# A change to a kernel

A Trainium2 kernel in Tile for eight cores. Each change is traced through the code before it is run; then its result is given, and at the end why.

## The inputs

From the reference program:

~~~python
D_MODEL = 2048
BATCH = 1
SEQ = 512
DEPTH = 1
EPS = 1e-6
MLA_HEADS = 8
QK_NOPE_DIM = 128
QK_ROPE_DIM = 64
V_HEAD_DIM = 128
QK_HEAD_DIM = QK_NOPE_DIM + QK_ROPE_DIM
Q_LORA_RANK = 512
KV_LORA_RANK = 512
MLA_WIDTH = MLA_HEADS * V_HEAD_DIM
CONV_GROUPS = 8
CONV_GROUP_DIM = 128
CONV_WIDTH = CONV_GROUPS * CONV_GROUP_DIM
MIX_WIDTH = MLA_WIDTH + CONV_WIDTH
CONV_KERNEL = 3
ROPE_THETA = 10000.0
Q_BLOCK = 128
IN_SPLITS = (Q_LORA_RANK, KV_LORA_RANK, QK_ROPE_DIM, CONV_WIDTH, CONV_WIDTH, CONV_WIDTH)
IN_WIDTH = sum(IN_SPLITS)
D_FF = 5632
kernel_name = "hymba_mla_shortconv_convffn_encoder_block"
_first_inputs = setup_float32
_narrow_inputs = setup_float32
~~~

The reference program's inputs, by name, type and shape, before any split over the cores:

~~~text
x: bfloat16 [1, 512, 2048]
attn_norm_g: bfloat16 [1, 2048]
w_in: bfloat16 [1, 2048, 4160]
q_a_norm_g: bfloat16 [1, 512]
kv_a_norm_g: bfloat16 [1, 512]
w_q_b: bfloat16 [1, 512, 1536]
w_kv_b: bfloat16 [1, 512, 2048]
sc_conv_w: bfloat16 [1, 3, 1024]
out_norm_attn_g: bfloat16 [1, 1024]
out_norm_conv_g: bfloat16 [1, 1024]
w_o: bfloat16 [1, 2048, 2048]
ffn_norm_g: bfloat16 [1, 2048]
w_ffn_up: bfloat16 [1, 2048, 11264]
ffn_conv_w: bfloat16 [1, 3, 11264]
ffn_conv_b: bfloat16 [1, 11264]
w_ffn_down: bfloat16 [1, 5632, 2048]
final_norm_g: bfloat16 [2048]
~~~

## The kernel

This version passes the check below.

~~~python
import math
import ml_dtypes
import numpy as np
from concourse import bass, mybir
BF = mybir.dt.bfloat16
F32 = mybir.dt.float32
HF = mybir.dt.float16
ACTF = mybir.ActivationFunctionType
OP = mybir.AluOpType
AX = mybir.AxisListType
PE = mybir.EngineType.PE
SP = mybir.EngineType.SP
EPS = 1e-6
S8 = ("core_a", "core_b", "hbm")
GROUPS = [list(range(8))]
NT = 4
def input_shard_spec():
    return {
        "x": (None, S8, None),
        "w_q_b": (None, None, S8),
        "w_kv_b": (None, None, S8),
        "sc_conv_w": (None, None, S8),
        "out_norm_attn_g": (None, S8),
        "out_norm_conv_g": (None, S8),
        "w_o": (None, None, S8),
        "ffn_norm_g": (None, S8),
        "w_ffn_down": (None, None, S8),
        "final_norm_g": (S8,),
    }
def _tables():
    pos = np.arange(512, dtype=np.float32)
    inv = (1.0 / (10000.0 ** (np.arange(0, 64, 2, dtype=np.float32) / 64))).astype(np.float32)
    ang = pos[None, :] * inv[:, None]
    cos, sin = np.cos(ang), np.sin(ang)
    rope = np.concatenate([cos, cos, -sin, sin], axis=0)
    eye = np.eye(128, dtype=np.float32)
    dup = np.zeros((128, 128), np.float32)
    for k in range(128):
        dup[k, k % 64] = 1.0
        dup[k, k % 64 + 64] = 1.0
    return np.concatenate([eye, dup], axis=1).astype(ml_dtypes.bfloat16), rope.astype(np.float16)
def kernel(tc, ins, outs):
    nc = tc.nc
    out = outs[0]
    V, A, G, T = nc.vector, nc.scalar, nc.gpsimd, nc.tensor
    x = ins["x"]
    w_in = ins["w_in"]
    def dep(later, earlier):
        tc.add_manual_dep(
            later.ins,
            earlier.ins.name,
            mybir.DependencyInfo(mybir.DependencyClass.Sync, mybir.DependencyReason.DATA),
            reason="load order",
        )
    from contextlib import ExitStack
    with ExitStack() as es:
        cp = es.enter_context(tc.sbuf_pool(name="cp", bufs=1))
        ps = es.enter_context(tc.psum_pool(name="ps", bufs=1))
        es.enter_context(tc.manual_schedule(engines={PE, SP, mybir.EngineType.Activation, mybir.EngineType.DVE, mybir.EngineType.Pool}))
        def acc(name, dt=F32, n=512):
            return ps.tile([128, n], dt, name=name, tag="acc", bufs=6)
        def small(name, shape, dt=F32):
            return ps.tile(shape, dt, name=name, tag="small", bufs=2)
        tabb = cp.tile([128, 256], BF, name="tabb")
        eye = tabb[:, 0:128]
        dup = tabb[:, 128:256]
        ropet = cp.tile([128, 512], HF, name="ropet")
        rope = ropet[:]
        onesb = cp.tile([128, 128], BF, name="onesb")
        mhalf = cp.tile([128, 8], F32, name="mhalf")
        garow = cp.tile([16, 128], BF, name="garow", tag="garow")
        lrow = cp.tile([8, 128], BF, name="lrow")
        urow = cp.tile([8, 704], BF, name="urow")
        ga = cp.tile([128, 16], F32, name="ga")
        vec = cp.tile([128, 7], F32, name="vec")
        lvec = cp.tile([128, 8], F32, name="lvec")
        uvec = cp.tile([128, 48], F32, name="uvec")
        wo = cp.tile([128, 16, 256], BF, name="wo")
        UC = (256, 448)
        ug = [cp.tile([128, 16, c], BF, name=f"ug{i}") for i, c in enumerate(UC)]
        uv = [cp.tile([128, 16, c], BF, name=f"uv{i}") for i, c in enumerate(UC)]
        wd = cp.tile([128, 5, 8, 256], BF, name="wd")
        wdh = cp.tile([128, 4, 256], BF, name="wdh")
        gfin = cp.tile([128, 256], BF, name="gfin")
        r3 = [cp.tile([128, 8, 2, 260], BF, name=f"r3{h}") for h in range(2)]
        x2 = cp.tile([128, NT, 256], F32, name="x2")
        r2b = cp.tile([128, 512], F32, name="r2b")
        p1 = tc.sbuf_pool(name="p1", bufs=1)
        q1 = p1.__enter__()
        xT = [q1.tile([128, 8, 256], BF, name=f"xT{i}") for i in range(4)]
        rC = q1.tile([128, 8, 66], BF, name="rC")
        xra = q1.tile([64, 8, 256], BF, name="xra")
        xr = q1.tile([128, NT, 256], BF, name="xr")
        xo2 = q1.tile([64, 2048], BF, name="xo2")
        wg = [q1.tile([128, 16, 128], BF, name=f"wg{i}") for i in range(2)]
        wq = q1.tile([128, 4, 256], BF, name="wq")
        wkv = q1.tile([128, 4, 256], BF, name="wkv")
        payx = [q1.tile([128, 256], BF, name=f"payx{i}") for i in range(4)]
        payc = q1.tile([128, 66], BF, name="payc")
        pay1 = q1.tile([128, 512], HF, name="pay1")
        r1 = q1.tile([128, 8, 512], HF, name="r1")
        pays = q1.tile([128, 16], BF, name="pays")
        rs = q1.tile([128, 8, 16], BF, name="rs")
        payk = q1.tile([128, 64], HF, name="payk")
        rk = q1.tile([128, 8, 64], HF, name="rk")
        payy = [q1.tile([128, 264], BF, name=f"payy{h}") for h in range(2)]
        ry = [q1.tile([128, 8, 264], BF, name=f"ry{h}") for h in range(2)]
        payo = [q1.tile([128, 264], BF, name=f"payo{h}") for h in range(2)]
        ro = [q1.tile([128, 8, 264], BF, name=f"ro{h}") for h in range(2)]
        pay3 = [q1.tile([128, 260], BF, name=f"pay3{t}") for t in range(NT)]
        rx2 = q1.tile([128, 512], F32, name="rx2")
        rx4 = q1.tile([128, NT], F32, name="rx4")
        rx4s = q1.tile([128, NT], F32, name="rx4s")
        gcol = q1.tile([128, 1], F32, name="gcol")
        ropeo = q1.tile([128, 64], F32, name="ropeo")
        roperx = q1.tile([128, 64], F32, name="roperx")
        csq = q1.tile([128, 512], BF, name="csq", tag="csq")
        qa_ = q1
        xo = qa_.tile([128, 1024], BF, name="xo", tag="xo")
        wc = qa_.tile([128, 16, 128], BF, name="wc", tag="wc")
        wkr = qa_.tile([128, 16, 128], BF, name="wkr", tag="wkr")
        sqj = qa_.tile([128, 1024], BF, name="sqj", tag="sqj")
        tab_np, rope_np = _tables()
        tab_d = nc.inline_tensor(tab_np, name="tabs")
        rope_d = nc.inline_tensor(rope_np, name="ropes")
        spid = nc.sync.partition_id()
        A.dma_start(out=xo[:], in_=x[0].rearrange("t (h c) -> h t c", h=2))
        A.dma_start(out=tabb[:], in_=tab_d[:, :])
        A.dma_start(out=garow[:], in_=ins["attn_norm_g"][0].rearrange("(k p) -> k p", p=128))
        gpid = nc.gpsimd.partition_id()
        def win(off, k0=0, k1=16):
            return w_in[0, k0 * 128:k1 * 128, bass.ds(spid * 128 + off, 128)].rearrange("(k p) c -> p k c", p=128)
        nc.sync.dma_start(out=wc[:], in_=win(0))
        A.dma_start(out=lrow[0:4, :], in_=ins["q_a_norm_g"][0].rearrange("(k p) -> k p", p=128))
        A.dma_start(out=lrow[4:8, :], in_=ins["kv_a_norm_g"][0].rearrange("(k p) -> k p", p=128))
        cw = ins["ffn_conv_w"][0].rearrange("t (h c) -> h t c", h=2)
        cb = ins["ffn_conv_b"][0].rearrange("(h c) -> h c", h=2)
        for h in range(2):
            nc.sync.dma_start(out=urow[3 * h:3 * h + 3, :], in_=cw[h, :, bass.ds(spid * 704, 704)])
        nc.sync.dma_start(out=urow[6:8, :], in_=cb[:, bass.ds(spid * 704, 704)])
        V.memset(onesb[:], 1.0)
        V.memset(mhalf[:], -0.5)
        shared = xT + [rC, r1, rs, rk, ry[0], ry[1], ro[0], ro[1], r3[0], r3[1], xra]
        cc = es.enter_context(ExitStack())
        c1 = cc.enter_context(tc.collective(replica_groups=GROUPS, shared_outs=[b[:] for b in shared], sems=19))
        def hilo(dst, src, n, eps=0.0):
            V.tensor_scalar(dst[:, 0:n], src, eps, None, OP.add)
            return V.scalar_tensor_tensor(dst[:, n:2 * n], src, eps, dst[:, 0:n], OP.add, OP.subtract)
        def words(pay, c0, n, senders):
            w = pay[:, c0:c0 + 4 * n].bitcast(F32)
            V.memset(w[:, n:2 * n], EPS / senders)
            return w[:, 0:n]
        wy = [words(payy[h], 256, 2, 8) for h in range(2)]
        wo_ = [words(payo[h], 256, 2, 8) for h in range(2)]
        ws = words(pays, 0, 4, 4)
        w3 = [words(pay3[t], 256, 1, 8) for t in range(NT)]
        def sumr(dst, rcv, n):
            V.tensor_reduce(dst, rcv.bitcast(F32).rearrange("p r (s t) -> p t r s", s=2), AX.XY, OP.add)
        def bcast(coll, i, dst, src, pat):
            dst, src = dst[:], src[:]
            if src.dtype == BF:
                dst, src = dst.bitcast(F32), src.bitcast(F32)
            inc = coll.remote_dma_broadcast_einops(dst, src, remote_sem=coll.sems[i], repeat=pat)
            coll.wait_inc(coll.sems[i], inc, acquire=[dst])
            return coll.last_trigger
        P2 = "R p f -> S p R f"
        def rsqrt(dst, src):
            G.tensor_tensor(dst, src, mhalf[0:src.shape[0], 0:src.shape[-1]], OP.pow)
        def bc(name, r, dst, pool):
            hl = pool.tile([128, 2 * NT], BF, name=f"hl_{name}")
            hilo(hl[:], r, NT)
            for t in range(NT):
                for s in range(2):
                    T.matmul(dst[:, t * 128:(t + 1) * 128], hl[:, s * NT + t:s * NT + t + 1].to_broadcast([128, 128]), eye,
                             start=(s == 0), stop=(s == 1))
        def warm(n):
            pw = small("pw", [128, 256])
            for i in range(n):
                T.matmul(pw[:], onesb[:], onesb[:].unsqueeze(1).to_broadcast([128, 2, 128]), start=True, stop=True,
                         skip_group_check=True)
        warm(13)
        pg = small("pg", [128, 16], BF)
        T.transpose(pg[:], garow[:], eye[0:16, 0:16])
        V.tensor_copy(ga[:], pg[:])
        for i in range(4):
            pt = acc(f"pt{i}", BF, 256)
            for b in range(2):
                kk = i * 2 + b
                T.transpose(pt[:, b * 128:(b + 1) * 128], xo[:, kk * 128:(kk + 1) * 128], eye)
            V.tensor_tensor(
                payx[i][:].rearrange("p (b h t) -> p b h t", h=2, b=2),
                pt[:].rearrange("p (b h t) -> p b h t", b=2, h=2),
                ga[:].rearrange("p (h b) -> p b h", h=2)[:, i * 2:i * 2 + 2, :].unsqueeze(3).to_broadcast([128, 2, 2, 64]),
                OP.mult,
            )
            if i < 3:
                bcast(c1, (10, 11, 13)[i], xT[i], payx[i], P2)
            else:
                for b in range(2):
                    bs = slice(b * 128, b * 128 + 128)
                    bcast(c1, (14, 18)[b], xT[i][:, :, bs], payx[i][:, bs], P2)
        vrow = cp.tile([7, 128], BF, name="vrow", tag="garow")
        nc.sync.dma_start(out=vrow[0:1, :], in_=ins["out_norm_attn_g"][:, :])
        nc.sync.dma_start(out=vrow[1:2, :], in_=ins["out_norm_conv_g"][:, :])
        nc.sync.dma_start(out=vrow[2:4, :], in_=ins["ffn_norm_g"][0].rearrange("(k p) -> k p", p=128))
        nc.sync.dma_start(out=vrow[4:7, :], in_=ins["sc_conv_w"][0])
        warm(10)
        def xk(k):
            h, b = divmod(k, 8)
            c0 = (b % 2 * 2 + h) * 64
            return xT[b // 2][:, :, c0:c0 + 64]
        KORD = [0, 1, 8, 9, 2, 3, 10, 11, 4, 5, 12, 13, 6, 14, 7, 15]
        pc = [acc(f"pc{h}", F32, 256) for h in range(2)]
        def c_mm(n, h):
            k = KORD[n]
            T.matmul(pc[h][:], wc[:, k, :], xk(k)[:, 4 * h:4 * h + 4, :], start=(n == 0), stop=(n == 15))
        ssx = q1.tile([128, 1], F32, name="ssx")
        A.activation(sqj[:], xo[:], ACTF.Square, scale=2048 ** -0.5, accum_out=ssx[:])
        sxh = q1.tile([128, 2], BF, name="sxh")
        hilo(sxh[:], ssx[:], 1, EPS / 2)
        pss = small("pss", [128, 1])
        for s in range(2):
            T.matmul(pss[:], dup, sxh[:, s:s + 1], start=(s == 0), stop=(s == 1))
        warm(4)
        mse = q1.tile([128, 1], F32, name="mse")
        V.tensor_copy(mse[:], pss[:])
        rxo = q1.tile([128, 1], F32, name="rxo")
        rsqrt(rxo[:], mse[:])
        V.tensor_copy(payc[:, 64:65], rxo[:])
        V.tensor_copy(payc[:, 65:66], rxo[:])
        for n in range(4):
            for h in range(2):
                c_mm(n, h)
        prx = small("prx", [128, 64])
        T.matmul(prx[:], payc[0:64, 64:65].to_broadcast([64, 128]), eye[0:64, 0:64], start=True, stop=True)
        lastx = V.tensor_copy(payc[:, 0:64], prx[:])
        bcast(c1, 0, rC, payc, P2)
        d = nc.sync.dma_start(out=wkv[:], in_=ins["w_kv_b"][0].rearrange("(k p) c -> p k c", p=128))
        dep(d, lastx)
        nc.sync.dma_start(out=ropet[:], in_=rope_d[:, :])
        rxb = rC[:, :, 0:64]
        pl = small("pl", [128, 8], BF)
        T.transpose(pl[:], lrow[:], eye[0:8, 0:8])
        V.tensor_copy(lvec[:], pl[:])
        G.tensor_copy(gcol[:], lvec[:, bass.ds(gpid, 1)])
        goa, goc, gf = vec[:, 0:1], vec[:, 1:2], vec[:, 2:4]
        scw = vec[:, 4:7]
        for hh in range(2):
            V.tensor_copy(rx4[64 * hh:64 * hh + 64, :], rC[64 * hh:64 * hh + 64, hh:8:2, 64])
        V.tensor_tensor(rx4s[:], rx4[:], rx4[:], OP.mult)
        for n in range(4, 14):
            for h in range(2):
                c_mm(n, h)
        for h in range(2):
            for n in range(14, 16):
                c_mm(n, h)
        for h in range(2):
            hs = slice(256 * h, 256 * h + 256)
            lastc = V.scalar_tensor_tensor(
                pay1[:, hs].rearrange("p (r t) -> p r t", r=4), pc[h][:].rearrange("p (r t) -> p r t", r=4), gcol[:],
                rxb[:, 4 * h:4 * h + 4, :], OP.mult, OP.mult)
            bcast(c1, (1, 15)[h], r1[:, :, hs], pay1[:, hs], P2)
            A.activation(csq[:, hs], pc[h][:], ACTF.Square)
        d = nc.sync.dma_start(out=wkr[:, :, 0:64], in_=w_in[0, :, 1024:1088].rearrange("(k p) c -> p k c", p=128))
        dep(d, lastc)
        pcs = small("pcs", [128, NT])
        for t in range(NT):
            T.matmul(pcs[:, t:t + 1], csq[:, t * 128:(t + 1) * 128], onesb[:, 0:1], start=True, stop=True)
        lasts = V.scalar_tensor_tensor(ws, pcs[:], 1.0 / 512, rx4s[:], OP.mult, OP.mult)
        bcast(c1, 2, rs, pays, P2)
        d = nc.sync.dma_start(out=wq[:, :, 0:192], in_=ins["w_q_b"][0].rearrange("(k p) c -> p k c", p=128))
        dep(d, lasts)
        nc.sync.dma_start(out=xo2[:], in_=x[0, :, :])
        nc.sync.dma_start(out=wg[0][:, 0:8, :], in_=win(1088 + 1024, 0, 8))
        pv = small("pv", [128, 7], BF)
        T.transpose(pv[:], vrow[:], eye[0:7, 0:7])
        V.tensor_copy(vec[:], pv[:])
        pz = {}
        def conv_mm(i, n0=0, n1=16):
            if i not in pz:
                pz[i] = acc(f"pz{i}")
            for n in range(n0, n1):
                k = n
                T.matmul(pz[i][:], wg[i][:, k, :], xk(k), start=(n == 0), stop=(n == 15))
        qb = q1
        qn = qb.tile([128, 512], HF, name="qn", tag="qn")
        qa = qb.tile([128, 512], HF, name="qa")
        kn = qb.tile([128, 512], HF, name="kn")
        vv = qb.tile([128, NT, 128], BF, name="vv")
        ssq = qb.tile([128, 2, NT], F32, name="ssq")
        ssq8 = ssq[:].rearrange("p a b -> p (a b)")
        rqk = qb.tile([128, 2, NT], F32, name="rqk")
        rqs = qb.tile([128, NT], F32, name="rqs")
        rkv = rqk[:, 1, :]
        pkn = acc("pkn")
        pvv = acc("pvv")
        for h in range(2):
            hs = slice(256 * h, 256 * h + 256)
            for k in range(4):
                T.matmul(pkn[:, hs], wkv[:, k, 0:128], r1[:, 4 + k, hs], start=(k == 0), stop=(k == 3))
            for t in (2 * h, 2 * h + 1):
                for k in range(4):
                    T.matmul(pvv[:, t * 128:(t + 1) * 128], r1[:, 4 + k, t * 128:(t + 1) * 128], wkv[:, k, 128:256],
                             start=(k == 0), stop=(k == 3))
        G.tensor_copy(ropeo[:], ropet[:, bass.ds(gpid * 64, 64)])
        V.tensor_tensor(roperx[:], ropeo[:], payc[:, 0:64], OP.mult)
        def q_stat(i):
            sumr(ssq[:, i, :], rs[:, 4 * i:4 * i + 4, :], NT)
            rsqrt(rqk[:, i, :], ssq[:, i, :])
        q_stat(1)
        V.tensor_copy(wkr[:, :, 64:96], wkr[:, :, 32:64])
        V.tensor_copy(wkr[:, :, 96:128], wkr[:, :, 0:32])
        pk = small("pk", [128, 64])
        for k in range(16):
            h, b = divmod(k, 8)
            c0 = (b % 2 * 2 + h) * 64
            T.matmul(pk[:], wkr[:, k, :], payx[b // 2][:, c0:c0 + 64], start=(k == 0), stop=(k == 15))
        prkv = acc("prkv")
        bc("rkv", rkv, prkv, qb)
        kro = q1.tile([128, 64], HF, name="kro")
        V.tensor_tensor(kro[:], pk[:], roperx[:], OP.mult)
        pk2 = small("pk2", [128, 64])
        T.matmul(pk2[:], dup, kro[:], start=True, stop=True)
        lastk = V.tensor_copy(payk[:], pk2[:])
        bcast(c1, 3, rk, payk, P2)
        q_stat(0)
        rkvb = qb.tile([128, 512], F32, name="rkvb", tag="rkvb")
        A.copy(rkvb[:], prkv[:])
        pqn = acc("pqn")
        for k in range(4):
            T.matmul(pqn[:], wq[:, k, 0:128], r1[:, k, :], start=(k == 0), stop=(k == 3))
        A.copy(qn[:], pqn[:])
        V.tensor_copy(wq[:, :, 192:224], wq[:, :, 160:192])
        V.tensor_copy(wq[:, :, 224:256], wq[:, :, 128:160])
        V.tensor_tensor(kn[:], pkn[:], rkvb[:], OP.mult)
        pqa = acc("pqa")
        for k in range(4):
            T.matmul(pqa[:], wq[:, k, 128:256], r1[:, k, :], start=(k == 0), stop=(k == 3))
        V.tensor_scalar(rqs[:], rqk[:, 0, :], 1.0 / math.sqrt(192.0), None, OP.mult)
        for h in range(2):
            hs = slice(256 * h, 256 * h + 256)
            V.tensor_tensor(qa[:, hs], pqa[:, hs], rope[:, hs], OP.mult)
        for t in range(NT):
            A.activation(vv[:, t, :], pvv[:, t * 128:(t + 1) * 128], ACTF.Copy, scale=rkv[:, t:t + 1])
        G.tensor_tensor(rx2[:].rearrange("p (r t) -> p r t", r=8), rxb, rxb, OP.mult)
        inc = c1.remote_dma_broadcast_einops(xra[:], xo2[:], remote_sem=c1.sems[12], rearrange="R p (S c) -> S p R c")
        c1.wait_inc(c1.sems[12], inc, acquire=[xra[:]])
        w_up = ins["w_ffn_up"]
        def wup(base, c0, n):
            return w_up[0, :, bass.ds(spid * 704 + base + c0, n)].rearrange("(k p) c -> p k c", p=128)
        d = nc.sync.dma_start(out=wg[0][:, 8:16, :], in_=win(1088 + 1024, 8, 16))
        dep(d, lastk)
        nc.sync.dma_start(out=wg[1][:], in_=win(1088 + 2048))
        wg.append(q1.tile([128, 16, 128], BF, name="wg2", tag="wc"))
        nc.sync.dma_start(out=wg[2][:], in_=win(1088))
        nc.sync.dma_start(out=wo[:], in_=ins["w_o"][0].rearrange("(k p) c -> p k c", p=128))
        nc.sync.dma_start(out=ug[0][:], in_=wup(0, 0, 256))
        mx = qb.tile([128, NT], F32, name="mx")
        nb = qb.tile([128, NT], F32, name="nb")
        sm = qb.tile([128, NT], F32, name="sm")
        ri = qb.tile([128, NT], F32, name="ri")
        pr = [qb.tile([128, 512], BF, name=f"pr{t}") for t in range(NT)]
        pT = qb.tile([128, NT, 512], BF, name="pT", tag="wkr")
        def soft_a(t):
            ss = acc(f"ss{t}")
            c = slice(t * 128, (t + 1) * 128)
            T.matmul(ss[:], qn[:, c], kn[:], start=True, stop=False)
            T.matmul(ss[:], qa[:, c], rk[:].rearrange("p r c -> p (r c)"), start=False, stop=True)
            V.tensor_reduce(mx[:, t:t + 1], ss[:], AX.X, OP.max)
            V.scalar_tensor_tensor(nb[:, t:t + 1], mx[:, t:t + 1], -1.0, rqs[:, t:t + 1], OP.mult, OP.mult)
            A.activation(pr[t][:], ss[:], ACTF.Exp, bias=nb[:, t:t + 1], scale=rqs[:, t:t + 1],
                         accum_out=sm[:, t:t + 1])
        def soft_b(t):
            V.reciprocal(ri[:, t:t + 1], sm[:, t:t + 1])
            V.tensor_scalar(pr[t][:], pr[t][:], ri[:, t:t + 1], None, OP.mult)
        conv_mm(0, 0, 3)
        soft_a(0)
        soft_a(1)
        soft_b(0)
        soft_a(2)
        soft_b(1)
        soft_a(3)
        soft_b(2)
        soft_b(3)
        zs0 = qb.tile([128, 512], F32, name="zs0", tag="rkvb")
        tp = qb.tile([128, 514], BF, name="tp")
        cu = qb.tile([128, 512], F32, name="cu")
        osq = qb.tile([128, 512], BF, name="osq")
        def pv_t(t):
            pp = acc("pp", BF, 512)
            for k in range(NT):
                T.transpose(pp[:, k * 128:(k + 1) * 128], pr[t][:, k * 128:(k + 1) * 128], eye)
            A.copy(pT[:, :, t * 128:(t + 1) * 128], pp[:].rearrange("p (k c) -> p k c", k=NT))
        def pv_a(h):
            po = acc("po", F32, 256)
            hs = slice(h * 256, (h + 1) * 256)
            for k in range(NT):
                T.matmul(po[:], vv[:, k, :], pT[:, k, hs], start=(k == 0), stop=(k == NT - 1))
            A.activation(osq[:, hs], po[:], ACTF.Square, scale=1024 ** -0.5)
            V.tensor_scalar(payo[h][:, 0:256], po[:], goa, None, OP.mult)
        def pv_b(h):
            pos = small("pos", [128, 2])
            for j in range(2):
                t = 2 * h + j
                T.matmul(pos[:, j:j + 1], osq[:, t * 128:(t + 1) * 128], onesb[:, 0:1], start=True, stop=True)
            last = V.tensor_copy(wo_[h], pos[:])
            bcast(c1, 4 + h, ro[h], payo[h], P2)
            return last
        conv_mm(0, 3, 16)
        V.tensor_tensor(zs0[:], pz[0][:], rx2[:], OP.mult)
        pv_t(0)
        pv_t(1)
        conv_mm(1, 0, 4)
        pv_a(0)
        pv_t(2)
        pv_t(3)
        conv_mm(1, 4, 8)
        lasto = pv_b(0)
        pv_a(1)
        conv_mm(1, 8, 12)
        pv_b(1)
        conv_mm(1, 12, 16)
        V.memset(tp[:, 0:1], 0.0)
        V.memset(tp[:, 513:514], 0.0)
        V.tensor_tensor(tp[:, 1:513], pz[1][:], zs0[:], OP.mult)
        for h in range(2):
            c0 = 256 * h
            A.mul(cu[:, c0:c0 + 256], tp[:, 1 + c0:257 + c0], scw[:, 1:2])
        def conv_cu(h):
            c0 = 256 * h
            cuh = cu[:, c0:c0 + 256]
            V.scalar_tensor_tensor(cuh, tp[:, c0:c0 + 256], scw[:, 0:1], cuh, OP.mult, OP.add)
            V.scalar_tensor_tensor(cuh, tp[:, 2 + c0:258 + c0], scw[:, 2:3], cuh, OP.mult, OP.add)
        conv_cu(0)
        pz2 = [acc(f"pz2{h}", F32, 256) for h in range(2)]
        def gate_b(h, n0=0, n1=16):
            for n in range(n0, n1):
                k = n
                T.matmul(pz2[h][:], wg[2][:, k, :], xk(k)[:, 4 * h:4 * h + 4, :], start=(n == 0), stop=(n == 15))
        gate_b(0)
        for hh in range(2):
            G.tensor_copy(xr[64 * hh:64 * hh + 64, :, :], xra[:, hh:8:2, :])
        yv = qb.tile([128, 512], BF, name="yv", tag="csq")
        ysq = qb.tile([128, 512], BF, name="ysq", tag="qn")
        def y_a(h):
            hs = slice(h * 256, (h + 1) * 256)
            V.tensor_tensor(yv[:, hs], pz2[h][:], cu[:, hs], OP.mult)
            A.activation(ysq[:, hs], yv[:, hs], ACTF.Square, scale=1024 ** -0.5)
            V.tensor_scalar(payy[h][:, 0:256], yv[:, hs], goc, None, OP.mult)
        def y_b(h):
            pys = small("pys", [128, 2])
            for j in range(2):
                t = 2 * h + j
                T.matmul(pys[:, j:j + 1], ysq[:, t * 128:(t + 1) * 128], onesb[:, 0:1], start=True, stop=True)
            last = V.tensor_tensor(wy[h], pys[:], rx4s[:, 2 * h:2 * h + 2], OP.mult)
            bcast(c1, 6 + h, ry[h], payy[h], P2)
            return last
        ra = qb.tile([128, NT], F32, name="ra")
        rc = qb.tile([128, NT], F32, name="rc")
        def stat(dst, sums_ap, tag):
            nn = sums_ap.shape[2] // 4
            tmp = qb.tile([128, nn], F32, name=f"st_{tag}")
            sumr(tmp[:], sums_ap, nn)
            rsqrt(dst, tmp[:])
        xc = qb.tile([128, NT, 256], F32, name="xc")
        x2h = qb.tile([128, NT, 256], BF, name="x2h", tag="sqj")
        pat, pcv = {}, {}
        def attn_stat(h):
            stat(ra[:, 2 * h:2 * h + 2], ro[h][:, :, 256:264], f"ra{h}")
        def conv_stat(h):
            stat(rc[:, 2 * h:2 * h + 2], ry[h][:, :, 256:264], f"rc{h}")
        def conv_stat_b(h):
            V.tensor_tensor(rc[:, 2 * h:2 * h + 2], rc[:, 2 * h:2 * h + 2], rx4[:, 2 * h:2 * h + 2], OP.mult)
        def attn_mm(t):
            h, j = divmod(t, 2)
            pat[t] = acc(f"pat{t}", F32, 256)
            for k in range(8):
                T.matmul(pat[t][:], ro[h][:, k, j * 128:(j + 1) * 128], wo[:, k, :], start=(k == 0), stop=(k == 7))
        def attn_ev(t):
            V.scalar_tensor_tensor(xc[:, t, :], pat[t][:], ra[:, t:t + 1], xr[:, t, :], OP.mult, OP.add)
        def conv_mm2(t):
            h, j = divmod(t, 2)
            pcv[t] = acc(f"pcv{t}", F32, 256)
            for k in range(8):
                T.matmul(pcv[t][:], ry[h][:, k, j * 128:(j + 1) * 128], wo[:, 8 + k, :], start=(k == 0), stop=(k == 7))
        def conv_ev2(t):
            V.scalar_tensor_tensor(x2h[:, t, :], pcv[t][:], rc[:, t:t + 1], xc[:, t, :], OP.mult, OP.add)
            return A.activation(yv[:, 0:256], x2h[:, t, :], ACTF.Square, scale=2048 ** -0.5, accum_out=w3[t])
        def conv_wo(t):
            conv_mm2(t)
            conv_ev2(t)
        p2 = {}
        def x2_tr(t):
            p2[t] = acc(f"p2{t}", BF, 256)
            for f in range(2):
                T.transpose(p2[t][:, f * 128:f * 128 + 128], x2h[:, t, f * 128:(f + 1) * 128], eye)
        def x2_send(t):
            last = V.tensor_tensor(pay3[t][:, 0:256].rearrange("p (f c) -> p f c", f=2), p2[t][:].rearrange("p (f c) -> p f c", f=2),
                            gf.unsqueeze(2).to_broadcast([128, 2, 128]), OP.mult)
            h, j = divmod(t, 2)
            bcast(c1, (8, 9, 16, 17)[t], r3[h][:, :, j, :], pay3[t], P2)
            return last
        def x2_fp(t):
            V.scalar_tensor_tensor(x2[:, t, :], pcv[t][:], rc[:, t:t + 1], xc[:, t, :], OP.mult, OP.add)
        w_dn = ins["w_ffn_down"]
        def load_wd(j):
            return nc.sync.dma_start(
                out=wd[:, j, :, :],
                in_=w_dn[0].rearrange("(r q) c -> q r c", q=704)[j * 128:(j + 1) * 128])
        y_a(0)
        conv_cu(1)
        gate_b(1)
        y_b(0)
        y_a(1)
        attn_stat(0)
        attn_mm(0)
        y_b(1)
        attn_stat(1)
        attn_mm(1)
        attn_ev(0)
        attn_ev(1)
        conv_mm2(0)
        conv_stat(0)
        conv_stat_b(0)
        conv_ev2(0)
        conv_mm2(1)
        x2_tr(0)
        conv_stat(1)
        conv_ev2(1)
        x2_send(0)
        attn_mm(2)
        x2_tr(1)
        x2_send(1)
        conv_stat_b(1)
        attn_ev(2)
        x2_fp(0)
        attn_mm(3)
        conv_mm2(2)
        x2_fp(1)
        attn_ev(3)
        conv_ev2(2)
        conv_mm2(3)
        x2_tr(2)
        conv_ev2(3)
        last2 = x2_send(2)
        x2_fp(2)
        x2_fp(3)
        r2 = cp.tile([128, NT], F32, name="r2")
        r2hl = cp.tile([128, 8], BF, name="r2hl")
        pr2 = acc("pr2")
        def r2_stat(h):
            h2 = slice(2 * h, 2 * h + 2)
            tmp = cp.tile([128, 2], F32, name=f"st_r2{h}")
            V.tensor_reduce(tmp[:], r3[h][:, :, :, 256:260].bitcast(F32).rearrange("p r j s -> p j r s"), AX.XY, OP.add)
            rsqrt(r2[:, h2], tmp[:])
            hilo(r2hl[:, 4 * h:4 * h + 4], r2[:, h2], 2)
        def r2_bc(h):
            for j in range(2):
                t = 2 * h + j
                for s in range(2):
                    c = 4 * h + 2 * s + j
                    T.matmul(pr2[:, t * 128:(t + 1) * 128], r2hl[:, c:c + 1].to_broadcast([128, 128]), eye,
                             start=(s == 0), stop=(s == 1))
            A.copy(r2b[:, h * 256:(h + 1) * 256], pr2[:, h * 256:(h + 1) * 256])
        pus = {}
        def up_mm(j, gate, halves=(0, 1), ks=range(16)):
            if (j, gate) not in pus:
                pus[(j, gate)] = acc(f"pu{j}{int(gate)}")
            pu_ = pus[(j, gate)]
            if j < 5:
                w = (ug if gate else uv)[0 if j < 2 else 1]
                c0 = (j if j < 2 else j - 2) * 128
            else:
                w, c0 = wmix, 0
            for h in halves:
                for k in ks:
                    T.matmul(pu_[:, h * 256:(h + 1) * 256], w[:, k, c0:c0 + 128], r3[h][:, k // 2, :, (k % 2) * 128:(k % 2) * 128 + 128],
                             start=(k == 0), stop=(k == 15))
            return pu_
        up_mm(0, True, (0,), range(0, 8))
        x2_tr(3)
        last3 = x2_send(3)
        pu = small("pu", [128, 48], BF)
        for j in range(5):
            T.transpose(pu[:, 8 * j:8 * j + 8], urow[:, j * 128:(j + 1) * 128], eye[0:8, 0:8])
        T.transpose(pu[:, 40:48], urow[:, 576:704], eye[0:8, 0:8])
        V.tensor_copy(uvec[:], pu[:])
        pm = small("pm", [64, 8], BF)
        T.transpose(pm[:], urow[:, 640:704], eye[0:8, 0:8])
        um = cp.tile([128, 4], F32, name="um")
        V.tensor_copy(um[0:64, 0:3], pm[:, 0:3])
        V.tensor_copy(um[0:64, 3:4], pm[:, 6:7])
        V.tensor_copy(um[64:128, 0:3], uvec[64:128, 43:46])
        V.tensor_copy(um[64:128, 3:4], uvec[64:128, 47:48])
        up_mm(0, True, (0,), range(8, 16))
        d = nc.sync.dma_start(out=uv[0][:], in_=wup(5632, 0, 256))
        dep(d, last3)
        nc.sync.dma_start(out=ug[1][:], in_=wup(0, 256, 448))
        nc.sync.dma_start(out=uv[1][:], in_=wup(5632, 256, 448))
        for j in range(5):
            load_wd(j)
        for half in range(2):
            nc.sync.dma_start(
                out=wdh[64 * half:64 * half + 64, :, :],
                in_=w_dn[0].rearrange("(m h q) c -> h q m c", h=2, q=704)[half, 640:704])
        nc.sync.dma_start(out=gfin[:], in_=ins["final_norm_g"][:].unsqueeze(0).to_broadcast([128, 256]))
        r2_stat(0)
        r2_stat(1)
        cc.close()
        p1.__exit__(None, None, None)
        q2 = es.enter_context(tc.sbuf_pool(name="p2", bufs=1, reuse_waits="tile"))
        ar = [q2.tile([128, 8, 512], BF, name=f"ar{j}") for j in range(6)]
        r4 = [q2.tile([128, 8, 260], BF, name=f"r4{t}") for t in range(NT - 1)]
        r4 += [q2.tile([128, 8, 192], BF, name="r43"), q2.tile([128, 8, 70], BF, name="r44")]
        av = [q2.tile([128, 512], BF, name=f"av{j}") for j in range(6)]
        pay4 = [q2.tile([128, 260], BF, name=f"pay4{t}") for t in range(NT - 1)]
        pay4 += [q2.tile([128, 192], BF, name="pay43"), q2.tile([128, 70], BF, name="pay44")]
        w4 = [words(pay4[t], 256, 1, 8) for t in range(NT - 1)]
        w44 = pay4[4][:, 64:70].bitcast(F32)
        V.memset(w44[:, 2:3], EPS / 8)
        w4 += [w44[:, 0:1], w44[:, 1:2]]
        cc2 = es.enter_context(ExitStack())
        c2 = cc2.enter_context(tc.collective(replica_groups=GROUPS, shared_outs=[b[:] for b in ar], sems=6))
        prs = [q2.tile([128, 514], BF, name=f"prs{i}") for i in range(3)]
        for i in range(3):
            V.memset(prs[i][:, 0:1], 0.0)
            V.memset(prs[i][:, 513:514], 0.0)
        cnt = [0]
        wmix = q2.tile([128, 16, 128], BF, name="wmix")
        def up_ew(pu_, w0, w1, w2, bb, name):
            p = prs[cnt[0] % 3]
            cnt[0] += 1
            u = q2.tile([128, 512], F32, name=f"u_{name}", tag="u", bufs=4)
            V.tensor_tensor(p[:, 1:513], pu_[:], r2b[:], OP.mult)
            A.activation(u[:], p[:, 1:513], ACTF.Identity, scale=w1, bias=bb)
            V.scalar_tensor_tensor(u[:], p[:, 0:512], w0, u[:], OP.mult, OP.add)
            V.scalar_tensor_tensor(u[:], p[:, 2:514], w2, u[:], OP.mult, OP.add)
            return u
        def silu(dst, src):
            A.activation(dst, src, ACTF.Silu)
        sg = {}
        def taps(j, half):
            return [uvec[:, 8 * j + c:8 * j + c + 1] for c in (3 * half, 3 * half + 1, 3 * half + 2, 6 + half)]
        def gate_ew(j):
            u = up_ew(pus[(j, True)], *taps(j, 0), f"g{j}")
            s = q2.tile([128, 512], BF, name=f"sg{j}", tag="sg", bufs=3)
            silu(s[:], u[:])
            sg[j] = s
        def val_ew(j):
            u = up_ew(pus[(j, False)], *taps(j, 1), f"v{j}")
            V.tensor_tensor(av[j][:], u[:], sg[j][:], OP.mult)
            bcast(c2, j, ar[j], av[j], P2)
        up_mm(1, True, (0,))
        r2_bc(0)
        up_mm(0, True, (1,))
        r2_bc(1)
        gate_ew(0)
        up_mm(1, True, (1,))
        gate_ew(1)
        for j in (0, 1):
            up_mm(j, False)
            val_ew(j)
        G.tensor_copy(wmix[:, :, 0:64], ug[1][:, :, 384:448])
        G.tensor_copy(wmix[:, :, 64:128], uv[1][:, :, 384:448])
        for j in (2, 3):
            up_mm(j, True)
            gate_ew(j)
        for j in (2, 3):
            up_mm(j, False)
            val_ew(j)
        up_mm(5, True)
        u = up_ew(pus[(5, True)], um[:, 0:1], um[:, 1:2], um[:, 2:3], um[:, 3:4], "m")
        s = q2.tile([128, 512], BF, name="sg5", tag="sg", bufs=3)
        silu(s[64:128, :], u[0:64, :])
        V.tensor_tensor(av[5][64:128, :], u[64:128, :], s[64:128, :], OP.mult)
        inc = c2.remote_dma_broadcast_einops(ar[5][64:128], av[5][64:128], remote_sem=c2.sems[5], repeat=P2)
        c2.wait_inc(c2.sems[5], inc, acquire=[ar[5][64:128]])
        up_mm(4, True)
        gate_ew(4)
        up_mm(4, False)
        val_ew(4)
        G.tensor_copy(ar[5][0:64, 1:8:2, :], ar[5][64:128, 0:8:2, :])
        cc2.close()
        c3 = es.enter_context(tc.collective(replica_groups=GROUPS, shared_outs=[b[:] for b in r4], sems=5))
        LAST = NT - 1
        parts = [(t, 0, 256) for t in range(LAST)] + [(LAST, 0, 192), (LAST, 192, 64)]
        pd = [acc(f"pd{i}", F32, n) for i, (_, _, n) in enumerate(parts)]
        started = set()
        def dn_j(i, j, last=False):
            t, c0, n = parts[i]
            ts = slice(t * 128, t * 128 + 128)
            nr = 8 if j < 5 else 4
            for r in range(nr):
                if j < 5:
                    lhs, rhs = ar[j][:, r, ts], wd[:, j, r, c0:c0 + n]
                else:
                    lhs, rhs = ar[5][:, 2 * r + 1, ts], wdh[:, r, c0:c0 + n]
                T.matmul(pd[i][:], lhs, rhs, start=i not in started, stop=last and r == nr - 1, skip_group_check=True)
                started.add(i)
        def finish(t):
            st = q2.tile([128, 1], F32, name=f"fs{t}")
            if t < LAST:
                sumr(st[:], r4[t][:, :, 256:260], 1)
            else:
                V.tensor_reduce(st[:], r4[4][:, :, 64:70].bitcast(F32), AX.XY, OP.add)
            rf = q2.tile([128, 1], F32, name=f"rf{t}")
            rsqrt(rf[:], st[:])
            ot = q2.tile([128, 8, 256], BF, name=f"ot{t}", tag="ot", bufs=2)
            if t < LAST:
                V.tensor_scalar(ot[:], r4[t][:, :, 0:256], rf[:], None, OP.mult)
            else:
                A.mul(ot[:, :, 192:256], r4[4][:, :, 0:64], rf[:])
                V.tensor_scalar(ot[:, :, 0:192], r4[3][:], rf[:], None, OP.mult)
            return ot
        def store(t, ot):
            return nc.sync.dma_start(out=out[0, t * 128:(t + 1) * 128, :], in_=ot[:].rearrange("p r c -> p (r c)"))
        def tail(i):
            t, c0, n = parts[i]
            x3 = q2.tile([128, 256], F32, name=f"x3{i}", tag="x3", bufs=2)
            V.tensor_tensor(x3[:, 0:n], pd[i][:], x2[:, t, c0:c0 + n], OP.add)
            s3 = q2.tile([128, 256], BF, name=f"s3{i}", tag="s3", bufs=2)
            if i <= LAST:
                A.activation(s3[:, 0:n], x3[:, 0:n], ACTF.Square, scale=2048 ** -0.5, accum_out=w4[i])
            else:
                V.scalar_tensor_tensor(s3[:, 0:n], x3[:, 0:n], 1.0 / 2048, x3[:, 0:n], OP.mult, OP.mult, accum_out=w4[i])
            last = V.tensor_tensor(pay4[i][:, 0:n], x3[:, 0:n], gfin[:, c0:c0 + n], OP.mult)
            bcast(c3, i, r4[i], pay4[i], P2)
            return last
        for j in (0, 1):
            for i in range(LAST):
                dn_j(i, j)
        for i in range(LAST + 2):
            for j in (0, 1, 2, 3, 5, 4):
                if j > 1 or i >= LAST:
                    dn_j(i, j, j == 4)
            lastp = tail(i)
            if 0 < i < LAST:
                store(i - 1, finish(i - 1))
            elif i == LAST:
                held = finish(LAST - 1)
        dep(store(LAST - 1, held), lastp)
        store(LAST, finish(LAST))
~~~

## The check

Each version is built for the chip and then run in the instruction-level simulator with its race detector on. The run must end, and the outputs must be finite and agree with the reference within bounds. A version can fail by a data race, a semaphore race, a deadlock, NaN or inf, wrong values, a read of memory that it has not written, or a refusal by the build. The simulator fills memory that was never written with NaN and refuses most reads of bytes that still belong to an earlier tile. Tile gives a tile its slot at its first write; tiles of one tag take their slots in the order in which the code first writes them, while other ready work may be reordered; a deadlock over slots is found when the kernel is built.

## Change 1, to the kernel above

~~~diff
--- before.py
+++ after.py
@@ -112,7 +112,7 @@
         rx4 = q1.tile([128, NT], F32, name="rx4")
         rx4s = q1.tile([128, NT], F32, name="rx4s")
         gcol = q1.tile([128, 1], F32, name="gcol")
-        ropeo = q1.tile([128, 64], F32, name="ropeo")
+        ropeo = q1.tile([128, 64], HF, name="ropeo")
         roperx = q1.tile([128, 64], F32, name="roperx")
         csq = q1.tile([128, 512], BF, name="csq", tag="csq")
         qa_ = q1
@@ -235,9 +235,11 @@
         T.matmul(prx[:], payc[0:64, 64:65].to_broadcast([64, 128]), eye[0:64, 0:64], start=True, stop=True)
         lastx = V.tensor_copy(payc[:, 0:64], prx[:])
         bcast(c1, 0, rC, payc, P2)
-        d = nc.sync.dma_start(out=wkv[:], in_=ins["w_kv_b"][0].rearrange("(k p) c -> p k c", p=128))
+        d = nc.sync.dma_start(out=wg[0][:, 0:8, :], in_=win(1088 + 1024, 0, 8))
         dep(d, lastx)
-        nc.sync.dma_start(out=ropet[:], in_=rope_d[:, :])
+        nc.sync.dma_start(out=wkv[:], in_=ins["w_kv_b"][0].rearrange("(k p) c -> p k c", p=128))
+        nc.sync.dma_start(out=ropeo[:], in_=rope_d[:, bass.ds(spid * 64, 64)])
+        nc.sync.dma_start(out=wg[0][:, 8:16, :], in_=win(1088 + 1024, 8, 16))
         rxb = rC[:, :, 0:64]
         pl = small("pl", [128, 8], BF)
         T.transpose(pl[:], lrow[:], eye[0:8, 0:8])
@@ -245,14 +247,8 @@
         G.tensor_copy(gcol[:], lvec[:, bass.ds(gpid, 1)])
         goa, goc, gf = vec[:, 0:1], vec[:, 1:2], vec[:, 2:4]
         scw = vec[:, 4:7]
-        for hh in range(2):
-            V.tensor_copy(rx4[64 * hh:64 * hh + 64, :], rC[64 * hh:64 * hh + 64, hh:8:2, 64])
-        V.tensor_tensor(rx4s[:], rx4[:], rx4[:], OP.mult)
-        for n in range(4, 14):
-            for h in range(2):
-                c_mm(n, h)
-        for h in range(2):
-            for n in range(14, 16):
+        for n0, n1, h in ((4, 8, 0), (4, 8, 1), (8, 12, 0), (8, 12, 1), (12, 16, 0), (12, 16, 1)):
+            for n in range(n0, n1):
                 c_mm(n, h)
         for h in range(2):
             hs = slice(256 * h, 256 * h + 256)
@@ -263,6 +259,9 @@
             A.activation(csq[:, hs], pc[h][:], ACTF.Square)
         d = nc.sync.dma_start(out=wkr[:, :, 0:64], in_=w_in[0, :, 1024:1088].rearrange("(k p) c -> p k c", p=128))
         dep(d, lastc)
+        for hh in range(2):
+            V.tensor_copy(rx4[64 * hh:64 * hh + 64, :], rC[64 * hh:64 * hh + 64, hh:8:2, 64])
+        V.tensor_tensor(rx4s[:], rx4[:], rx4[:], OP.mult)
         pcs = small("pcs", [128, NT])
         for t in range(NT):
             T.matmul(pcs[:, t:t + 1], csq[:, t * 128:(t + 1) * 128], onesb[:, 0:1], start=True, stop=True)
@@ -270,8 +269,9 @@
         bcast(c1, 2, rs, pays, P2)
         d = nc.sync.dma_start(out=wq[:, :, 0:192], in_=ins["w_q_b"][0].rearrange("(k p) c -> p k c", p=128))
         dep(d, lasts)
-        nc.sync.dma_start(out=xo2[:], in_=x[0, :, :])
-        nc.sync.dma_start(out=wg[0][:, 0:8, :], in_=win(1088 + 1024, 0, 8))
+        nc.sync.dma_start(out=ropet[:], in_=rope_d[:, :])
+        nc.sync.dma_start(out=wg[1][:, 0:8, :], in_=win(1088 + 2048, 0, 8))
+        G.tensor_tensor(rx2[:].rearrange("p (r t) -> p r t", r=8), rxb, rxb, OP.mult)
         pv = small("pv", [128, 7], BF)
         T.transpose(pv[:], vrow[:], eye[0:7, 0:7])
         V.tensor_copy(vec[:], pv[:])
@@ -292,17 +292,23 @@
         rqk = qb.tile([128, 2, NT], F32, name="rqk")
         rqs = qb.tile([128, NT], F32, name="rqs")
         rkv = rqk[:, 1, :]
+        zs0 = qb.tile([128, 512], F32, name="zs0")
+        conv_mm(0)
+        V.tensor_tensor(zs0[:], pz[0][:], rx2[:], OP.mult)
         pkn = acc("pkn")
         pvv = acc("pvv")
-        for h in range(2):
+        def kn_mm(h):
             hs = slice(256 * h, 256 * h + 256)
             for k in range(4):
                 T.matmul(pkn[:, hs], wkv[:, k, 0:128], r1[:, 4 + k, hs], start=(k == 0), stop=(k == 3))
+        def v_mm(h):
             for t in (2 * h, 2 * h + 1):
                 for k in range(4):
                     T.matmul(pvv[:, t * 128:(t + 1) * 128], r1[:, 4 + k, t * 128:(t + 1) * 128], wkv[:, k, 128:256],
                              start=(k == 0), stop=(k == 3))
-        G.tensor_copy(ropeo[:], ropet[:, bass.ds(gpid * 64, 64)])
+        kn_mm(0)
+        v_mm(0)
+        kn_mm(1)
         V.tensor_tensor(roperx[:], ropeo[:], payc[:, 0:64], OP.mult)
         def q_stat(i):
             sumr(ssq[:, i, :], rs[:, 4 * i:4 * i + 4, :], NT)
@@ -336,25 +342,24 @@
         pqa = acc("pqa")
         for k in range(4):
             T.matmul(pqa[:], wq[:, k, 128:256], r1[:, k, :], start=(k == 0), stop=(k == 3))
+        v_mm(1)
         V.tensor_scalar(rqs[:], rqk[:, 0, :], 1.0 / math.sqrt(192.0), None, OP.mult)
         for h in range(2):
             hs = slice(256 * h, 256 * h + 256)
             V.tensor_tensor(qa[:, hs], pqa[:, hs], rope[:, hs], OP.mult)
         for t in range(NT):
             A.activation(vv[:, t, :], pvv[:, t * 128:(t + 1) * 128], ACTF.Copy, scale=rkv[:, t:t + 1])
-        G.tensor_tensor(rx2[:].rearrange("p (r t) -> p r t", r=8), rxb, rxb, OP.mult)
-        inc = c1.remote_dma_broadcast_einops(xra[:], xo2[:], remote_sem=c1.sems[12], rearrange="R p (S c) -> S p R c")
-        c1.wait_inc(c1.sems[12], inc, acquire=[xra[:]])
         w_up = ins["w_ffn_up"]
         def wup(base, c0, n):
             return w_up[0, :, bass.ds(spid * 704 + base + c0, n)].rearrange("(k p) c -> p k c", p=128)
-        d = nc.sync.dma_start(out=wg[0][:, 8:16, :], in_=win(1088 + 1024, 8, 16))
+        d = nc.sync.dma_start(out=wg[1][:, 8:16, :], in_=win(1088 + 2048, 8, 16))
         dep(d, lastk)
-        nc.sync.dma_start(out=wg[1][:], in_=win(1088 + 2048))
         wg.append(q1.tile([128, 16, 128], BF, name="wg2", tag="wc"))
         nc.sync.dma_start(out=wg[2][:], in_=win(1088))
+        nc.sync.dma_start(out=xo2[:], in_=x[0, :, :])
         nc.sync.dma_start(out=wo[:], in_=ins["w_o"][0].rearrange("(k p) c -> p k c", p=128))
-        nc.sync.dma_start(out=ug[0][:], in_=wup(0, 0, 256))
+        inc = c1.remote_dma_broadcast_einops(xra[:], xo2[:], remote_sem=c1.sems[12], rearrange="R p (S c) -> S p R c")
+        c1.wait_inc(c1.sems[12], inc, acquire=[xra[:]])
         mx = qb.tile([128, NT], F32, name="mx")
         nb = qb.tile([128, NT], F32, name="nb")
         sm = qb.tile([128, NT], F32, name="sm")
@@ -373,7 +378,6 @@
         def soft_b(t):
             V.reciprocal(ri[:, t:t + 1], sm[:, t:t + 1])
             V.tensor_scalar(pr[t][:], pr[t][:], ri[:, t:t + 1], None, OP.mult)
-        conv_mm(0, 0, 3)
         soft_a(0)
         soft_a(1)
         soft_b(0)
@@ -382,9 +386,8 @@
         soft_a(3)
         soft_b(2)
         soft_b(3)
-        zs0 = qb.tile([128, 512], F32, name="zs0", tag="rkvb")
         tp = qb.tile([128, 514], BF, name="tp")
-        cu = qb.tile([128, 512], F32, name="cu")
+        cu = qb.tile([128, 512], F32, name="cu", tag="rkvb")
         osq = qb.tile([128, 512], BF, name="osq")
         def pv_t(t):
             pp = acc("pp", BF, 512)
@@ -392,7 +395,7 @@
                 T.transpose(pp[:, k * 128:(k + 1) * 128], pr[t][:, k * 128:(k + 1) * 128], eye)
             A.copy(pT[:, :, t * 128:(t + 1) * 128], pp[:].rearrange("p (k c) -> p k c", k=NT))
         def pv_a(h):
-            po = acc("po", F32, 256)
+            po = small("po", [128, 256])
             hs = slice(h * 256, (h + 1) * 256)
             for k in range(NT):
                 T.matmul(po[:], vv[:, k, :], pT[:, k, hs], start=(k == 0), stop=(k == NT - 1))
@@ -406,19 +409,20 @@
             last = V.tensor_copy(wo_[h], pos[:])
             bcast(c1, 4 + h, ro[h], payo[h], P2)
             return last
-        conv_mm(0, 3, 16)
-        V.tensor_tensor(zs0[:], pz[0][:], rx2[:], OP.mult)
+        conv_mm(1, 0, 4)
         pv_t(0)
         pv_t(1)
-        conv_mm(1, 0, 4)
+        conv_mm(1, 4, 6)
         pv_a(0)
         pv_t(2)
         pv_t(3)
-        conv_mm(1, 4, 8)
-        lasto = pv_b(0)
+        conv_mm(1, 6, 9)
+        pv_b(0)
         pv_a(1)
-        conv_mm(1, 8, 12)
-        pv_b(1)
+        conv_mm(1, 9, 12)
+        lasto = pv_b(1)
+        d = nc.sync.dma_start(out=ug[0][:], in_=wup(0, 0, 256))
+        dep(d, lasto)
         conv_mm(1, 12, 16)
         V.memset(tp[:, 0:1], 0.0)
         V.memset(tp[:, 513:514], 0.0)
~~~

### Trace

1. Hunks in order.
 - `ropeo` becomes HF.
 - The SP loads after `lastx` become `wg[0]` k 0..7, `wkv`, `ropeo` (64 columns of `rope_d` at `spid * 64`), `wg[0]` k 8..15.
 - `c_mm` n=4..15 is reordered, and `rx4`/`rx4s` move after the `pay1` products.
 - After `wq` come `ropet`, `wg[1]` k 0..7, and `rx2` on Pool.
 - `zs0` gets its own tag, and `conv_mm(0)` runs whole before `pkn`.
 - `kn_mm`/`v_mm` are split, with `v_mm(1)` after `pqa`.
 - `xo2` and the `xra` broadcast move behind the `wg[2]` load; `ug[0]` moves to after `pv_b(1)`.
 - `cu` takes tag `rkvb`; `po` goes from tag `acc` to `small`; `conv_mm(1)` is cut 4/6/9/12/16.

2. `ropeo`. Who writes it before `V.tensor_tensor(roperx[:], ropeo[:], payc[:, 0:64], OP.mult)`? The Pool copy is gone; the writer is now the SP load `rope_d[:, bass.ds(spid * 64, 64)]`. Core 0 takes columns 0..63 and core 7 takes 448..511, inside the 512, the same slice the Pool copy took with `gpid * 64`. Source and tile are both fp16, so the HWDGE load makes no cast, which the Trainium skill reserves for GpSimd's DMAs. The product reads fp16 and bf16 from SBUF and writes F32. All 128x64 elements are written, and Tile tracks the read after the load.

3. `ropet`. Its only remaining reader is `rope[:, hs]` in the `qa` product. The load follows `wq` on SP, and the read comes later in program order, so the dependency is tracked. No Pool read of it is left.

4. `c_mm`. Trips n=0..3 run for both halves before `prx`. The tuple loop then gives 4..7, 8..11, 12..15 for h=0 and h=1 alternately: each half gets n=0..15 once, with start at 0 and stop at 15. `pc[0]` and `pc[1]` are separate tiles, so could one start clear the other's bits? Two live `acc` tiles hold different banks, and the clear covers one bank only.

5. `rx4`. Readers are `rx4s`, then `ws` through `lasts`, later `wy` and `conv_stat_b`. The writes now stand after the `pay1` products but before `pcs` and `lasts`. The first Vector read of `rC` is now through `rxb`; `wait_inc(..., acquire=[dst])` attaches to the tile, whichever reader is first.

6. `rx2` on Pool. It needs `rC`, whose broadcast from every core is triggered earlier. Could Pool block a trigger that another core needs for `rC`? Triggers 10, 11, 13, 14, 18, 0, 1, 15 and 2 are all ahead of it in the code, so no cross-core cycle arises. Its write precedes the `zs0` read in program order.

7. `conv_mm(0)` early. It reads `wg[0]` k 0..15: both halves are loaded after `lastx`, neither waiting on anything from this region. It reads all of `xT`, all broadcast before. With n=0 start and n=15 stop, `pz0` is complete before `zs0`. The later split calls on index 0 are removed (0..2 and 3..15), so nothing is accumulated twice. Index 1 is called with 0..4, 4..6, 6..9, 9..12, 12..16: sixteen trips, no gap.

8. Projections. `kn_mm(0)` and `kn_mm(1)` use columns 0..255 and 256..511 of `pkn`; each group closes before the next opens. `v_mm(0)` covers t=0,1 and `v_mm(1)` t=2,3. The start of t=2 clears bits, not data, in `pvv`, and t=0,1 are finished. The Activation reads into `vv` stand after `v_mm(1)`. `wkv` and `r1` are not rewritten between.

9. `acc` rotation, six slots. pt0..3 take 0..3, pc0 4, pc1 5, pz0 0, pkn 1, pvv 2, prkv 3, pqn 4, pqa 5.
 - ss0 takes 0, freed by `zs0`; its first matmul reads `qn` and `kn`, so `rkvb`, `kn` and `qn` have by then freed three more slots, enough for ss1, ss2 and ss3.
 - Then pz1, the four pp, pz2[0] and pz2[1] take slots as they are freed.
 - Is pz1 freed by then? `V.tensor_tensor(tp[:, 1:513], pz[1][:], ...)` precedes `gate_b(1)` and needs only earlier work.

10. Later `acc` tiles, in the order of their first writes: pat0, pat1, pcv0, pcv1, p20, pat2, p21, pat3, pcv2, pcv3, p22. pcv2 can take the slot freed by `x2_send(0)`, written before `attn_mm(2)`; pcv3 the one freed by `x2_send(1)`, written before `attn_mm(3)`. Then come pu0T, p23, pu1T, pr2 and pu0F, on slots freed from `x2_fp(0)` (line order) through `x2_fp(2)`. Each release precedes the reuse.

11. `small`, two slots. Order: ..., pk, pk2, po0, pos0, po1, pos1, pys0. po0 reuses pk's slot, freed by `kro`; pos0 reuses pk2's, freed by `payk`. po1 needs po0 freed by the Square and the `payo` multiply, both written before it; pos1 needs pos0's copy. A `po` row is 1 KiB, within one bank. Its Activation and Vector readers share that bank, a collision hazard by the Trainium skill if unordered; Tile serializes two engines on one bank of a tensor.

12. SBUF tags. `zs0` adds 2048 bytes and `cu` gives 2048 back; `ropeo` saves 128. `cu` is first written by `A.mul` after `kn` has read `rkvb`, so the slot is free. `zs0` lives to the `tp` product and no longer shares that slot.

13. SP queue. Does an SP wait depend on something behind it? Order: wkr (`lastc`), wq (`lasts`), ropet, wg1 first half, wg1 second half (`lastk`), wg2 (slot of `wc`, free after `c_mm`), xo2, wo, ug[0] (`lasto`), vrow having gone before. `lastk` needs `wkr`, `ropeo` and `payc`: all issued earlier. `lasto` needs `po`, so `qn`, `rk`, `wkv` and the wg1 halves that `conv_mm(1)` reads first: earlier again. `up_mm(0, ...)` reads `ug[0]` before `last3`, and `ug[0]` is issued ahead of the `uv[0]` load that waits for `last3`.

14. `xra`. The trigger is still between sems 3 and 4. It waits for `xo2`, whose load hangs on `lastk`. The Pool work that chain needs, such as `rx2` and the `rsqrt` call of `q_stat(1)`, is ahead of it. The reader, the `xr` copy, comes after `gate_b(0)`, with the acquire in place. Each semaphore index is still used once.

15. Weighing. No unwritten read, doubled accumulation, slot cycle or dtype error turned up. The riskiest new access is the whole `conv_mm(0)` with `zs0` ahead of the projections, closed by the `wg[0]` loads and `rx2` both standing earlier; next is `po` in `small`, closed by step 11. The forecast is a pass.

Verdict before the run: it passes the check (chance of passing: 90 in 100).

### Result

The version passed the check.

## Why change 1 passed

A near version read memory that it had not written, or went out of bounds:

~~~text
concourse.bass_interp.WorkerFailure: Worker process crashed during simulation: 1 (exit code 1), 2 (exit code 1), 4 (exit code 1), 5 (exit code 1), 6 (exit code 1), 7 (exit code 1)
Worker 1 raised RuntimeError: Attempt to read data for sbuf tensor xo2_135 (id: 36) accessed memory that's uninitialized
(The other workers' errors are in this exception's `raised`, and on stderr.)
~~~

From that version to this one:

~~~diff
--- before.py
+++ after.py
@@ -350,6 +350,4 @@
         for t in range(NT):
             A.activation(vv[:, t, :], pvv[:, t * 128:(t + 1) * 128], ACTF.Copy, scale=rkv[:, t:t + 1])
-        inc = c1.remote_dma_broadcast_einops(xra[:], xo2[:], remote_sem=c1.sems[12], rearrange="R p (S c) -> S p R c")
-        c1.wait_inc(c1.sems[12], inc, acquire=[xra[:]])
         w_up = ins["w_ffn_up"]
         def wup(base, c0, n):
@@ -361,4 +359,6 @@
         nc.sync.dma_start(out=xo2[:], in_=x[0, :, :])
         nc.sync.dma_start(out=wo[:], in_=ins["w_o"][0].rearrange("(k p) c -> p k c", p=128))
+        inc = c1.remote_dma_broadcast_einops(xra[:], xo2[:], remote_sem=c1.sems[12], rearrange="R p (S c) -> S p R c")
+        c1.wait_inc(c1.sems[12], inc, acquire=[xra[:]])
         mx = qb.tile([128, NT], F32, name="mx")
         nb = qb.tile([128, NT], F32, name="nb")
~~~

The change moves the load of `xo2` behind `wg[2]`, and `xo2` has one reader: the push `remote_dma_broadcast_einops(xra[:], xo2[:], ...)`. The only write is `nc.sync.dma_start(out=xo2[:], in_=x[0, :, :])`. Tile builds a read-after-write wait from the order in which the code states the accesses, so the load must be written before the push.

The near version left the push where it stood, after the `vv` copies, with the load now below it. At that point `xo2` had no writer, so nothing could be waited for, and the send read bytes never written. The message names it: "sbuf tensor xo2_135 ... accessed memory that's uninitialized". The differing lines are only the push and its `wait_inc`, moved below the `xo2` and `wo` loads.

In this version the load precedes the push, so the send waits for it. The `wait_inc` executes nothing itself; with `acquire=[xra[:]]` it makes the later `xr` copies, written after `gate_b(0)`, wait for the count. In the kernel before the change, the load stood after `wq`, well above the push.

The rule comes from Tile's tracking by stated order; the message confirms the fault. The simulator's pass settles nothing about the chip.

The trace in hindsight. The forecast was right. Step 14 is the one that matters: it says the trigger "waits for `xo2`", but gives no order of the two lines; step 13's list puts `xo2` before `wo`, and the push is printed after both. Step 15 ranked `conv_mm(0)` as riskiest, while the near version broke at `xo2`.

Step 13's list starts at wkr and omits the earlier loads of wg0, wkv and ropeo, which is incomplete, not wrong. Step 14's "whose load hangs on `lastk`" holds through the SP queue: the explicit `dep` is on the second `wg[1]` load, and the `xo2` load is issued behind it.

Recounts of the `small` order and `conv_mm(1)` pieces hold. The pass settles the doubts about slots and cross-core cycles for the build and simulator.

To carry over. When a load is moved later in a Tile kernel, check that every reader of its tile, remote sends included, is still written below it, since a read stated before the only write gets no wait.
